# A change to a kernel

A Trainium2 kernel in raw Bass. Each change is traced through the code before it is run; then its result is given, and at the end why.

## The inputs

From the reference program:

~~~python
D_MODEL = 1024
BATCH = 1
SEQ = 512
DEPTH = 1
DEC_BATCH = 8
DEC_SEQ = 8
PAST_LEN = 1024
PAGE_SIZE = 128
MIX_WIDTH = D_MODEL
ATTN_WIDTH = MIX_WIDTH // 2
LRU_WIDTH = MIX_WIDTH - ATTN_WIDTH
N_HEADS = 4
V_DIM = ATTN_WIDTH // N_HEADS
QK_DIM = V_DIM // 2
N_LRU_BLOCKS = 8
LRU_BLOCK = LRU_WIDTH // N_LRU_BLOCKS
CONV_W = 4
LRU_C = 8.0
IN_WIDTH = 3 * ATTN_WIDTH + 2 * LRU_WIDTH
N_GROUPS = 4
EXPERTS_PER_GROUP = 8
N_EXPERTS = N_GROUPS * EXPERTS_PER_GROUP
TOP_K = 2
D_EXPERT = D_MODEL // 4
Q_BLOCK = 128
LN_EPS = 1e-5
DEEPNORM_ALPHA = (2 * DEPTH) ** 0.25
DEEPNORM_BETA = (8 * DEPTH) ** -0.25
kernel_name = 'hymba_diffattn_rglru_hmoe_step'
F32 = jnp.float32
~~~

The reference program's inputs, by name, type and shape:

~~~text
x_prompt: float32 [1, 512, 1024]
x_sample: float32 [8, 8, 1024]
cache_k: float32 [1, 80, 128, 4, 128]
cache_v: float32 [1, 80, 128, 4, 128]
state_h: float32 [1, 8, 512]
state_conv: float32 [1, 8, 3, 512]
page_table: int32 [8, 8]
w_in: float32 [1, 1024, 2560]
lambda_q1: float32 [1, 64]
lambda_k1: float32 [1, 64]
lambda_q2: float32 [1, 64]
lambda_k2: float32 [1, 64]
subln_g: float32 [1, 128]
conv_w: float32 [1, 4, 512]
conv_b: float32 [1, 512]
w_rg_a: float32 [1, 8, 64, 64]
b_rg_a: float32 [1, 8, 64]
w_rg_x: float32 [1, 8, 64, 64]
b_rg_x: float32 [1, 8, 64]
lru_lambda: float32 [1, 512]
w_out: float32 [1, 1024, 1024]
ln1_g: float32 [1, 1024]
ln1_b: float32 [1, 1024]
w_group_router: float32 [1, 1024, 4]
b_group_router: float32 [1, 4]
w_expert_router: float32 [1, 1024, 32]
b_expert_router: float32 [1, 32]
w_gate_e: float32 [1, 32, 1024, 256]
w_up_e: float32 [1, 32, 1024, 256]
w_down_e: float32 [1, 32, 256, 1024]
ln2_g: float32 [1, 1024]
ln2_b: float32 [1, 1024]
~~~

## The kernel

This version passes the check below. Parts that the changes do not touch are left out, as marked.

~~~python
from contextlib import ExitStack
import concourse.bass as bass
from concourse import mybir
F32, I32 = mybir.dt.float32, mybir.dt.int32
BF16, F16 = mybir.dt.bfloat16, mybir.dt.float16
ALU, ACT, AX = mybir.AluOpType, mybir.ActivationFunctionType, mybir.AxisListType
P = 128
D, SEQ, NB, SD, PAST, PAGE = 1024, 512, 8, 8, 1024, 128
NPG = PAST // PAGE
TS = NB * SD
T = SEQ + TS
NT = (T + P - 1) // P
KD = D // P
NH, W = 4, 512
IN_W = 5 * W
NBLK, BLK = 8, 64
HALF = T // 2
XSEG = SEQ + 3
SSEG = SD + 3
XLW = XSEG + NB * SSEG
NG, EPG, NE, FE = 4, 8, 32, 256
CAP = 64
RING = 3
FIRST_X = 3
PAIR0 = NE // 2
PAIRS = PAIR0 + 9
NPAIR = PAIRS + 1
ROUND0, ROUNDS = PAIR0 // RING, PAIRS // RING
TAB0 = 2 * RING * (ROUND0 - 1)
NEXTRA = 2 * PAIRS - NE
I_PAIRS, I_TAB = 0, 1
I_FULL = I_TAB + 2 * PAIRS - TAB0
I_REST, I_PREV = I_FULL + 1, I_FULL + RING
MOREQ = 8
SPARE = 2048
ALPHA, EPS, LRU_C = 2.0 ** 0.25, 1e-5, 8.0
LAM_INIT = 0.8 - 0.6
NEG = -1e30
GUW, DW = 2 * KD * FE, 2 * D
TILEW = GUW + DW
A_XT = 0
A_V = 0
A_XL = 4608
A_LRU = A_XL + 4 * XLW + 4
A_TMP = A_XL
A_KT, A_PE, A_PT, A_V1 = A_XL, A_XL + 4 * 1152, A_XL + 6 * 1152, A_XL + 7 * 1152
A_VN = 18560
A_BD = A_VN + NT * W
A_STG = A_BD + 2 * 4 * P
A_MSK = A_STG + 4 * W
A_WIN = 2 * 2 * TILEW
A_CAT = A_WIN + 2 * KD * W
A_KN = A_CAT + KD * T
A_QD = A_KN + NH * T
A_MOE = RING * 2 * TILEW
A_X1T = A_MOE
A_QZ = A_QD + NB * NH * 32
A_RT = A_X1T + KD * T
A_X = A_QZ + NH * 2 * SEQ
A_MORE = A_X - 4 * D
A_LN = A_X + NT * D
A_SM = A_LN + 2 * D
A_END = 53180
DVE_SUMS = 2
def build(nc, A, O):
    es = ExitStack()
    with es:
        def sem(name):
            return es.enter_context(nc.semaphore(name))
        arena = es.enter_context(nc.sbuf_tensor("arena", [P, A_END], F32))
        ps = es.enter_context(nc.psum_tensor("ps", [P, 8, 512], F32))
        x1_dram = nc.dram_tensor("x1_rows", (2 * T, D), F32, kind="Internal").ap()
        y_rows = nc.dram_tensor("y_rows", (2 * T, D), F32, kind="Internal").ap()
        def area(at, *dims):
            n = 1
            for d in dims:
                n *= d
            v = arena[:, at:at + n]
            if len(dims) == 2:
                v = v.rearrange("p (a b) -> p a b", b=dims[1])
            if len(dims) == 3:
                v = v.rearrange("p (a b c) -> p a b c", b=dims[1], c=dims[2])
            return v
        top = [A_SM]
        def small(*dims):
            n = 1
            for d in dims:
                n *= d
            at = top[0]
            top[0] += n
            assert top[0] <= A_END, top[0]
            return area(at, *dims)
        rtop = [A_RT]
        def rtemp(*dims):
            n = 1
            for d in dims:
                n *= d
            at = rtop[0]
            rtop[0] += n
            assert rtop[0] <= A_X, rtop[0]
            return area(at, *dims)
# ... lines 102 to 112 left out
        A_SPARE = A_X
# ... lines 114 to 128 left out
        wT = [area(A_TMP + 6 * SEQ + i * SEQ, SEQ) for i in range(2)]
        assert A_TMP + 8 * SEQ <= A_V1 and A_V1 + NPG * W <= A_VN and A_LRU + 20 * T <= A_VN
        def pages(*parts):
            return [area(at + g * W, W) for at, n in parts for g in range(n)]
        kpages = [pages((A_WIN + NPG * W, 8)), pages((A_QZ + NH * SEQ, 4), (A_V1 + NPG * W, 3), (A_BD + W, 1)), pages((A_WIN, 8))]
        vpages = [pages((A_V1, 8)), pages((A_V, 8)), pages((A_KN, 4), (A_VN, 4))]
        assert A_V1 + (NPG + 3) * W <= A_VN and 4 * W <= NH * T and A_QZ + NH * SEQ + 4 * W <= A_X
        kT = area(A_KT, NH, 1152)
        pes = [area(A_QZ, 9, P), area(A_STG + W, 9, P)]
        assert A_QZ + 1152 <= A_QZ + NH * SEQ and W + 1152 <= 4 * W
        pT = area(A_PT, 9, P)
        osm = [area(A_STG + i * P, P) for i in range(2)]
        oTs = area(A_STG + 2 * P, NB, 32)
        oTq = area(A_STG + 2 * W, NB, 32)
        oTr = area(A_STG + 3 * W, NB, 32)
        wout = area(A_WIN, KD, D)
        x1T = area(A_X1T, KD, T)
        xg = [area(A_MOE, D), area(A_MORE, D), area(A_MORE + D, D)]
        xTm = area(A_MOE + D, KD, P)
        sg = [area(A_MOE + 2 * D + i * P, P) for i in range(2)]
        hid = [area(A_MOE + 2 * D + (2 + i) * P, P) for i in range(2)]
        hT = [area(A_MOE + 2 * D + (4 + i) * P, P) for i in range(2)]
        ysb = [area(at, D) for at in (A_MOE + 2 * D + 6 * P, A_MORE + 2 * D, A_MORE + 3 * D)]
        assert A_MOE + 2 * D + 6 * P + 2 * W <= A_MORE
        yg = area(0, NT, 2, D)
        diag = area(A_MOE, 2 * NT, P)
        out2 = area(2 * NT * D, NT, D)
        sqr = area(3 * NT * D, 2, D)
        assert (3 * NT + 2) * D <= A_MOE
        ident = small(P)
        qcur = small(NH, 32)
        prm = small(4, 40)
        ends = small(4, 36)
        cl = small(4, 4)
        g08 = small(1)
        lex = small(4, 1)
        parti, partf = small(1).bitcast(I32), small(1)
        sc = small(32)
        mx, sm, rc = small(2, 2, NH), small(2, 2, NH), small(2, 2, NH)
        st = small(12)
        mv = small(NT, 2)
# ... lines 170 to 174 left out
        icur, jcur = small(RING).bitcast(I32), small(RING).bitcast(I32)
        wgt = small(2, NT)
        nhalf = small(NT)
        pw = small(NT)
        ssum, nmean, ssq, rstd2 = [small(NT) for _ in range(4)]
        eps2 = small(1)
        wr, rbias = rtemp(KD, NG + NE), rtemp(NG + NE)
        run, more, before, upto = rtemp(NE), rtemp(NE), rtemp(NE), rtemp(NE)
# ... lines 183 to 190 left out
        L = rtemp(NT, NG + NE)
# ... lines 192 to 202 left out
        at = A_X1T + 2 * NT * P
        assert A_MOE + D <= at
        pairoh = area(at, 2 * NT, NPAIR)
        cmp8 = area(at + 2 * NT * NPAIR, 2 * NT, NPAIR)
# ... lines 207 to 209 left out
        at = A_RT - NEXTRA * (NE + 1)
        assert at >= A_MOE + 2 * D + 6 * P + 2 * W
        xsel, xexp = area(at, NEXTRA, NE), area(at + NEXTRA * NE, NEXTRA)
        assert RING == 3 and I_PREV < 48 and 2 * T // (CAP + 1) <= NEXTRA
        s_x = [sem(f"x_in{t}") for t in range(NT)]; s_win0 = sem("w_in_first_half"); s_win = [sem(f"w_in{i}") for i in range(2)]
        s_par = sem("params_in"); s_bdin = sem("gate_blocks_in"); s_pt = sem("page_table_in")
# ... lines 216 to 240 left out
        s_x1d = sem("x1_stored"); s_x1t = sem("x1_transposed"); s_x1e = [sem(f"x1T_half{i}") for i in range(2)]
        s_lgt = sem("logits_psum")
        s_ln2 = sem("ln2_params_in")
        s_re = sem("route_exp_in"); s_rx = sem("route_exp"); s_oh = sem("choice_onehots"); s_rk = sem("ranks_psum")
        s_ab = sem("slot_onehots"); s_tab = sem("slot_table_psum"); s_idx = sem("slot_table_ready"); s_xinfo = sem("further_experts"); s_info = sem("routing_done")
        s_wgu = [[sem(f"w_gate_up{i}_{u}") for u in range(2)] for i in range(RING)]
        s_wd = [[sem(f"w_down{i}_{u}") for u in range(2)] for i in range(RING)]
        s_wsp = sem("spare_slot_weights");
        s_gi = sem("gather_index"); s_gx = [sem(f"rows_gathered{i}") for i in range(RING)]; s_xt = sem("rows_transposed")
        s_xa = sem("xTm_half0"); s_xd = sem("xTm_half1")
        s_gu = [sem(f"gate_up{i}") for i in range(2)]; s_sg = [sem(f"silu{i}") for i in range(2)]
        s_h = [sem(f"hidden{i}") for i in range(2)]; s_ht = [sem(f"hidden_T{i}") for i in range(2)]
        s_hc = [sem(f"hT_ready{i}") for i in range(2)]; s_y = sem("down")
        s_yc = sem("y_copied"); s_yd = [sem(f"y_stored{i}") for i in range(RING)]
        s_yi = sem("store_index")
        s_diag = sem("weights_on_diagonals"); s_yw = sem("rows_weighed")
        s_yg = [sem(f"y_gathered{i}") for i in range(NT)]
        s_mv2 = sem("ln2_mean"); s_sq2 = sem("ln2_squares")
        s_turn = sem("pool_turns"); s_sturn = sem("sync_turns")
        s_fin = sem("result_ready"); s_res = sem("result_stored")
        def rows(t):
            return P if t < NT - 1 else TS
        XL, GL, Q, K_, V_ = 3, 4, 0, 1, 2
        ORDER = [XL, Q, K_, V_, GL]
        w_in = A["w_in"][0]
        STEPS = []
        for i in range(NT - 1):
            n = min(NH, W // ((i + 1) * P))
            STEPS += [(i, range(h, h + n)) for h in range(0, NH, n)]
        ends_tile = [max(n for n, (j, _) in enumerate(STEPS) if j == i) for i in range(NT - 1)]
        def tile_ended(n, after):
            return ends_tile.index(n - after) if n - after in ends_tile else None
        def moe_pairs(engine):
            return engine.value_load(info[0:1, I_PAIRS:I_PAIRS + 1], min_val=PAIR0, max_val=PAIRS)
        def full_rounds(engine, further=0):
            return engine.value_load(info[0:1, I_FULL:I_FULL + 1], min_val=ROUND0, max_val=(PAIRS - further) // RING)
        def moe_size(engine):
            return full_rounds(engine), [engine.value_load(info[0:1, I_REST + n:I_REST + n + 1], min_val=0, max_val=1) for n in range(RING - 1)]
        block = es.enter_context(nc.Block())
        @block.sync
        def _(sp):
            def load_x(t):
                if t < NT - 1:
                    sp.dma_start(x[:, t, :], A["x_prompt"][0, t * P:(t + 1) * P, :]).then_inc(s_x[t], 16)
                else:
                    sp.dma_start(x[0:TS, t, :], A["x_sample"].rearrange("b s d -> (b s) d")).then_inc(s_x[t], 16)
            def load_w(n, cols, done):
                src = w_in[:, ORDER[n] * W:(ORDER[n] + 1) * W].rearrange("(k p) n -> p k n", p=P)
                sp.dma_start(win[n % 2][:, :, cols], src[:, :, cols]).then_inc(done, 16)
# ... lines 290 to 303 left out
            def keys(b):
                at = [sp.value_load(ptab[0:1, bass.ds(b * NPG + g, 1)], min_val=0, max_val=n_phys - 1) for g in range(NPG)]
                if b == 0:
                    sp.wait_ge(s_pj, 25)
                elif b == 1:
                    sp.wait_ge(s_ends, 1)
                elif b == 2:
                    sp.wait_ge(s_pj, 33)
                else:
                    sp.wait_ge(s_ktp[1], 4 * (b - 2))
                for g in range(NPG):
                    sp.dma_start(kpages[b % 3][g], ck[bass.ds(at[g] * PAGE, PAGE), :]).then_inc(s_kin[b % 3], 16)
# ... lines 316 to 330 left out
            def load_gate_up(e, at, done):
                sp.dma_start(arena[:, at:at + GUW // 2], wg[bass.ds(e * D, D), :].rearrange("(p k) f -> p (k f)", p=P)).then_inc(done, 16)
                sp.dma_start(arena[:, at + GUW // 2:at + GUW], wu[bass.ds(e * D, D), :].rearrange("(p k) f -> p (k f)", p=P)).then_inc(done, 16)
            def load_down(e, at, done):
                sp.dma_start(area(at, 2, D), wd[bass.ds(e * FE, FE), :].rearrange("(a p) d -> p a d", p=P)).then_inc(done, 16)
# ... lines 336 to 350 left out
            def next_pair(prev, slot, expert, parts=(0, 1)):
                experts = [expert(u) for u in range(2)]
                for u in parts:
                    sp.wait_ge(s_gu[u], RING * prev + slot + 1)
                    sp.sem_inc(s_sturn, 1)
                    load_gate_up(experts[u], (2 * slot + u) * TILEW, s_wgu[slot][u])
                for u in parts:
                    sp.wait_ge(s_y, RING * prev + slot + 1)
                    sp.sem_inc(s_sturn, 1)
                    load_down(experts[u], (2 * slot + u) * TILEW + GUW, s_wd[slot][u])
# ... lines 361 to 371 left out
            def from_table(prev, slot):
                next_pair(prev, slot, lambda u: sp.value_load(
                    info[0:1, bass.ds(2 * RING * (prev - (ROUND0 - 2)) + 2 * slot + u + I_TAB, 1)], min_val=0, max_val=NE - 1))
# ... lines 375 to 377 left out
            with sp.Fori(ROUND0 - 2, sp.value_load(info[0:1, I_PREV:I_PREV + 1], min_val=ROUND0 - 1, max_val=ROUNDS - 1)) as prev:
                for slot in range(RING):
                    from_table(prev, slot)
            for slot in range(RING - 1):
                with sp.If(rest[slot] > 0):
                    from_table(sp.value_load(info[0:1, I_PREV:I_PREV + 1], min_val=ROUND0 - 1, max_val=(PAIRS - slot - 1) // RING - 1), slot)
            sp.dma_start(x[:, 0:NT - 1, :], x1_dram[0:SEQ].rearrange("(t p) d -> p t d", p=P)).then_inc(s_ln2, 16)
            sp.dma_start(x[0:TS, NT - 1, :], x1_dram[SEQ:T]).then_inc(s_ln2, 16)
            sp.dma_start(lng, A["ln2_g"][0:1, :].to_broadcast([P, D])).then_inc(s_ln2, 16)
            sp.dma_start(lnb, A["ln2_b"][0:1, :].to_broadcast([P, D])).then_inc(s_ln2, 16)
            for slot in range(RING):
                sp.wait_ge(s_yd[slot], 16 * full + 16 * rest[slot] if slot < RING - 1 else 16 * full)
            sp.sem_inc(s_sturn, 1)
            for t in range(NT):
                r = rows(t)
                sp.dma_start(yg[0:r, t], y_rows.rearrange("(k n) d -> n k d", k=2)[t * P:t * P + r]).then_inc(s_yg[t], 16)
            for t in range(NT):
                sp.wait_ge(s_fin, t + 1)
                if t < NT - 1:
                    sp.dma_start(O["y_prompt"][0, t * P:(t + 1) * P, :], out2[:, t, :]).then_inc(s_res, 16)
                else:
                    sp.dma_start(O["y_sample"].rearrange("b s d -> (b s) d"), out2[0:TS, t, :]).then_inc(s_res, 16)
            sp.wait_ge(s_res, 16 * NT)
        @block.gpsimd
        def _(q):
            def pool_link(ins, state=[0]):
                state[0] += 1
                ins.then_inc(s_pch, 1)
                q.wait_ge(s_pch, state[0])
            g = nc.gpsimd
            pool_link(g.memset(ident, 0.0))
            g.affine_select(out=ident, in_=ident, compare_op=ALU.not_equal, fill=1.0, base=0,
                            pattern=[[-1, P]], channel_multiplier=1).then_inc(s_cst, 1)
            g.memset(rows_in, 0.0).then_inc(s_cst, 1)
# ... lines 412 to 440 left out
            def values(b, ready):
                at = [q.value_load(ptab[0:1, bass.ds(b * NPG + g, 1)], min_val=0, max_val=n_phys - 1) for g in range(NPG)]
                ready()
                for g_ in range(NPG):
                    q.dma_start(vpages[b % 3][g_], cv[bass.ds(at[g_] * PAGE, PAGE), :]).then_inc(s_vin[b % 3], 16)
            for t in range(NT):
# ... lines 447 to 449 left out
                else:
                    dst = O["k_sample"][0].rearrange("b s h d -> (b s) (h d)")
                q.dma_start(dst, kstage[0:rows(t), t % 2, :]).then_inc(s_kout[t % 2], 16)
            q.wait_ge(s_pev[0], 26)
            q.wait_ge(s_pev[1], 24)
# ... lines 455 to 458 left out
            def row_scale(i):
                q.wait_ge(s_var, i + 1)
                g.tensor_tensor(ss, ss, nhalf[:, 0:NH], ALU.pow).then_inc(s_rs, 1)
# ... lines 462 to 470 left out
            def query(b):
                q.wait_ge(s_sc, b)
                q.wait_ge(s_cst, 3)
                g.tensor_copy(qcur, qd[:, b, :, :] if isinstance(b, int) else
                              arena[:, bass.ds(A_QD + b * (NH * 32), NH * 32)].rearrange("p (h c) -> p h c", h=NH)).then_inc(s_qc, 1)
# ... lines 476 to 483 left out
            def tails_free():
                q.wait_ge(s_pvp, len(STEPS))
                q.wait_ge(s_dc, 2)
                q.wait_ge(s_out, 16 * 6)
# ... lines 488 to 499 left out
            def gather(slot, j):
                if isinstance(j, int):
                    q.sem_inc(s_gi, 1)
                    rows_at = idx[:, j:j + 1]
                else:
                    g.tensor_copy(icur[:, slot:slot + 1], idx[:, bass.ds(j, 1)]).then_inc(s_gi, 1)
                    q.wait_ge(s_gi, j + 1)
                    rows_at = icur[:, slot:slot + 1]
                q.sem_inc(s_turn, 1)
                q.indirect_dma_start(out=xg[slot], out_offset=None, in_=x1_dram, in_offset=bass.IndirectOffsetOnAxis(ap=rows_at, axis=0),
                                     bounds_check=2 * T - 1, oob_is_err=False).then_inc(s_gx[slot], 16)
            def next_gather(prev, slot):
                q.wait_ge(s_xt, 2 * (RING * prev + slot) + 2)
                q.wait_ge(s_gx[slot], 16 * prev + 16)
                q.wait_ge(s_info, 1)
                gather(slot, RING * prev + RING + slot)
            def store(r, slot):
# ... lines 517 to 528 left out
                q.indirect_dma_start(out=y_rows, out_offset=bass.IndirectOffsetOnAxis(ap=rows_at, axis=0), in_=ysb[slot], in_offset=None,
                                     bounds_check=2 * T - 1, oob_is_err=False).then_inc(s_yd[slot], 16)
            gather(0, 0)
            q.wait_ge(s_info, 1)
# ... lines 533 to 536 left out
            def last_full(further):
                return q.value_load(info[0:1, I_PREV:I_PREV + 1], min_val=ROUND0 - 1, max_val=(PAIRS - further) // RING - 1)
# ... lines 539 to 554 left out
        def o_transpose(pe, i):
            pe.wait_ge(s_on, i + 1)
            if i:
                pe.wait_ge(s_oe, i)
            for h in range(NH):
                last = nc.tensor.transpose(ps[:, 7, h * P:(h + 1) * P], osb[i % 2][:, h, :], ident)
            last.then_inc(s_ot, 1)
        @block.tensor
        def _(pe):
            mm, tr = nc.tensor.matmul, nc.tensor.transpose
            pe.wait_ge(s_cst, 1)
            def x_transpose(t):
                pe.wait_ge(s_x[t], 16)
                for half in range(2):
                    if t:
                        pe.wait_ge(s_xe[half], t)
                    for kk in range(4):
                        k = 4 * half + kk
                        last = tr(ps[:, 4 + half, kk * P:kk * P + rows(t)], x[0:rows(t), t, k * P:(k + 1) * P], ident[0:rows(t), 0:rows(t)])
                    last.then_inc(s_xtp, 1)
# ... lines 575 to 577 left out
            def bank_free():
                n = unit[0]
                unit[0] += 1
                if n >= 2:
                    pe.wait_ge(s_pev[n % 2], 2 * (n // 2))
                return 2 * (n % 2)
            def k_rows(t):
                if t >= 2:
                    pe.wait_ge(s_kc, t - 1)
                for h in range(NH):
                    last = tr(ps[0:rows(t), 4 + t % 2, h * P:(h + 1) * P], kTn[:, h, t * P:t * P + rows(t)], ident)
                last.then_inc(s_kt, 1)
# ... lines 590 to 647 left out
            def gate_half(c):
                m, h = c // 2, c % 2
                if c == 0:
                    pe.wait_ge(s_win[0], 80)
                else:
                    pe.wait_ge(s_pev[1], 24 + c)
                for k in range(KD):
                    last = mm(ps[:, 5, 0:HALF], win[0][:, k, m * P:(m + 1) * P], xT[:, k, h * HALF:(h + 1) * HALF], start=k == 0, stop=k == KD - 1)
                last.then_inc(s_pj, 1)
            def ends_rows():
                pe.wait_ge(s_pev[1], 32)
                pe.wait_ge(s_ends, 1)
                for t in range(4):
                    last = tr(ps[0:36, 5, t * P:(t + 1) * P], ends[:, t, :], ident)
                last.then_inc(s_endp, 1)
            def scores(n):
                i, heads = STEPS[n]
                w = (i + 1) * P
                if n >= 2:
                    pe.wait_ge(s_exp, n - 1)
                for j, h in enumerate(heads):
                    for m in range(2):
                        half = slice(64 * m, 64 * m + 64)
                        last = mm(ps[:, 2 * (n % 2) + m, j * w:(j + 1) * w], qs[half, h, i * P:(i + 1) * P], kTn[half, h, 0:w], start=True, stop=True)
                last.then_inc(s_sp, 1)
            def transposes(n):
                i, heads = STEPS[n]
                pe.wait_ge(s_w, n + 1)
                if n:
                    pe.wait_ge(s_wc, n)
                for kt in range(len(heads) * (i + 1)):
                    last = tr(ps[:, 4, kt * P:(kt + 1) * P], wdiff[n % 2][:, kt * P:(kt + 1) * P], ident)
                last.then_inc(s_wt, 1)
            def values(n):
                i, heads = STEPS[n]
                pe.wait_ge(s_wc, n + 1)
                if heads[0] == 0 and i:
                    pe.wait_ge(s_oc, i)
                for j, h in enumerate(heads):
                    for kt in range(i + 1):
                        at = j * (i + 1) + kt
                        last = mm(ps[:, 6, h * P:(h + 1) * P], wT[n % 2][:, at * P:(at + 1) * P], vn[:, kt, h * P:(h + 1) * P],
                                  start=kt == 0, stop=kt == i)
                last.then_inc(s_pvp, 1)
# ... lines 692 to 709 left out
            pe.wait_ge(s_wc, len(STEPS))
            def keys_transpose(b, u, g, first=False):
                if g == 0:
                    pe.wait_ge(s_kin[b % 3], 16 * NPG * (b // 3 + 1))
                if not (first and g < 2):
                    pe.wait_ge(s_ktc[g % 2], 4 * b + g // 2)
                for h in range(NH):
                    last = tr(ps[:, 3 + g % 2, h * P:(h + 1) * P], kpages[b % 3][g][:, h * P:(h + 1) * P], ident)
                last.then_inc(s_ktp[g % 2], 1)
            def sample_scores(b):
                pe.wait_ge(s_qc, b + 1)
                pe.wait_ge(s_exs, b)
                pe.wait_ge(s_cst, 3)
                for c in range(3):
                    pe.wait_ge(s_ktc[0], 4 * b + (2, 3, 4)[c])
                    pe.wait_ge(s_ktc[1], 4 * b + (1, 3, 4)[c])
                    for h in range(NH):
                        last = mm(ps[32 * h:32 * h + 32, c, 0:384], qcur[:, h, :], kT[:, h, c * 384:(c + 1) * 384], start=True, stop=True)
                last.then_inc(s_sc, 1)
            def probs_transpose(b, u, grp):
                k0, k1 = ((0, 4), (4, 8), (8, 9))[grp]
                if grp == 0:
                    pe.wait_ge(s_exs, b + 1)
                if grp == 2:
                    pe.wait_ge(s_pta, 2 * b + 1)
                for kt in range(k0, k1):
                    last = tr(ps[:, 5 + grp % 2, (kt - k0) * P:(kt - k0 + 1) * P], pes[u][:, kt, :], ident)
                last.then_inc(s_ptp, 1)
# ... lines 738 to 750 left out
            def combine(b, u):
                pe.wait_ge(s_os, b + 1)
                if not (isinstance(b, int) and b == 0):
                    pe.wait_ge(s_oct, b)
                mm(ps[:, 7, 256:288], osm[u], sel, start=True, stop=True).then_inc(s_cmb, 1)
            def sample(b, u, first=False, last=False):
                if not last:
                    keys_transpose(b + 1, 1 - u, 0)
# ... lines 759 to 783 left out
            def first_tile(half):
                ks = range(KD // 2 * half, KD // 2 * (half + 1))
                pe.wait_ge(s_wo[half], 16)
                for h in range(2):
                    for k in ks:
                        last = mm(ps[:, 3 + h, :], cat[:, k, 0:P], wout[:, k, h * W:(h + 1) * W], start=k == 0, stop=k == KD - 1)
                return last
# ... lines 791 to 799 left out
            def squares():
                pe.wait_ge(s_lc, 5)
                pe.wait_ge(s_sq, 1)
                mm(ps[:, 6, 0:NB * 32], ones, oTq.rearrange("p b c -> p (b c)"), start=True, stop=True).then_inc(s_sqm, 1)
            def x1_transpose(t):
                pe.wait_ge(s_x1, t + 1)
                for half in range(2):
                    if t:
                        pe.wait_ge(s_x1e[half], t)
                    for kk in range(4):
                        k = 4 * half + kk
                        last = tr(ps[:, 4 + half, kk * P:kk * P + rows(t)], x[0:rows(t), t, k * P:(k + 1) * P], ident[0:rows(t), 0:rows(t)])
                    last.then_inc(s_x1t, 1)
            def logits(t):
                if t == 0:
                    pe.wait_ge(s_rt, 64)
                for h in range(2):
                    pe.wait_ge(s_x1e[h], t + 1)
                for k in range(KD):
                    last = mm(ps[0:rows(t), 6, t * 36:t * 36 + 36], x1T[:, k, t * P:t * P + rows(t)], wr[:, k, :], start=k == 0, stop=k == KD - 1)
                last.then_inc(s_lgt, 1)
# ... lines 821 to 848 left out
            def keep_running(n):
                for _ in range(n):
                    mm(ps[:, 7, :], ident, lnb[:, 0:W], start=True, stop=True)
            keep_running(7)
            pe.wait_ge(s_oh, 1)
            for t in range(NT):
                mm(ps[:, 1, 0:NE], ones16, counts[:, t * NE:(t + 1) * NE], start=t == 0, stop=t == NT - 1)
            for b in (0, 3):
                mm(ps[:, b, 0:NT * NE], tri16, counts, start=True, stop=False)
                for t in range(1, NT):
                    last = mm(ps[:, b, t * NE:NT * NE], ones16, counts[:, 0:(NT - t) * NE], start=False, stop=b == 0 and t == NT - 1)
                if b == 0:
                    last.then_inc(s_rk, 1)
            for t in range(NT):
                last = mm(ps[:, 3, t * NE:(t + 1) * NE], ones16[0:1, :], exp64[0:1, :], start=False, stop=t == NT - 1)
            last.then_inc(s_rk, 1)
            keep_running(5)
            for n in range(2 * NT):
                pe.wait_ge(s_ab, n // NT + 1)
                last = mm(ps[:, 2, 0:NPAIR], posoh[:, n, :], pairrow[:, n, :], start=n == 0, stop=n == 2 * NT - 1)
            last.then_inc(s_tab, 1)
            keep_running(5)
            def rows_transpose(r, slot):
                pe.wait_ge(s_gx[slot], 16 * r + 16)
                for half in range(2):
                    for kk in range(4):
                        k = 4 * half + kk
                        last = tr(ps[:, 2 + half, kk * P:(kk + 1) * P], xg[slot].rearrange("p (c k) -> p k c", k=KD)[:, k, :], ident)
                    last.then_inc(s_xt, 1)
            rows_transpose(0, 0)
            def pair(r, slot):
                j = RING * r + slot
                pe.wait_ge(s_xa, j + 1)
                pe.wait_ge(s_xd, j + 1)
                spare = isinstance(j, int) and j == RING
                at = [A_SPARE if spare and u == 0 else (2 * slot + u) * TILEW for u in range(2)]
                for u in range(2):
                    if spare and u == 0:
                        pe.wait_ge(s_wsp, 48)
                    else:
                        pe.wait_ge(s_wgu[slot][u], 32 * r + 32)
                    gu = area(at[u], 2, KD, FE)
                    pe.wait_ge(s_info, 1)
                    for k in range(KD):
                        for fh in range(2):
                            last = mm(ps[fh * 64:fh * 64 + 64, u, 0:256], xTm[:, k, u * CAP:(u + 1) * CAP], gu[:, :, k, fh * P:(fh + 1) * P],
                                      start=k == 0, stop=k == KD - 1)
                    last.then_inc(s_gu[u], 1)
                def hidden_transpose(u):
                    pe.wait_ge(s_h[u], j + 1)
                    tr(ps[:, (4, 7)[u], 0:P], hid[u], ident).then_inc(s_ht[u], 1)
                hidden_transpose(0)
                rows_transpose(r if slot < RING - 1 else r + 1, (slot + 1) % RING)
                hidden_transpose(1)
                for u in range(2):
                    pe.wait_ge(s_hc[u], j + 1)
                    if not (spare and u == 0):
                        pe.wait_ge(s_wd[slot][u], 16 * r + 16)
                dn = [area(at[u] + GUW, 2, D) for u in range(2)]
                if not (isinstance(j, int) and j == 0):
                    pe.wait_ge(s_yc, j)
                pe.wait_ge(s_info, 1)
                for fh in range(2):
                    for dh in range(2):
                        for u in range(2):
                            last = mm(ps[u * 64:u * 64 + 64, 5 + dh, :], hT[u][:, fh * CAP:(fh + 1) * CAP], dn[u][:, fh, dh * W:(dh + 1) * W],
                                      start=fh == 0, stop=fh == 1)
                last.then_inc(s_y, 1)
            for r in range(2):
                for slot in range(RING):
                    pair(r, slot)
            full, rest = moe_size(pe)
            with pe.Fori(2, full) as r:
                for slot in range(RING):
                    pair(r, slot)
            for slot in range(RING - 1):
                with pe.If(rest[slot] > 0):
                    pair(full_rounds(pe, slot + 1), slot)
            pe.wait_ge(s_diag, 1)
            for _ in range(10):
                mm(ps[:, 7, :], ident, diag[:, 0:4, :].rearrange("p a b -> p (a b)"), start=True, stop=True)
            for t in range(DVE_SUMS, NT):
                r = rows(t)
                pe.wait_ge(s_yg[t], 16)
                if t >= DVE_SUMS + 2:
                    pe.wait_ge(s_mv2, t - 1)
                for h in range(2):
                    for k in range(2):
                        last = mm(ps[0:r, 2 * (t % 2) + h, :], diag[0:r, k * NT + t, 0:r], yg[0:r, t, k, h * W:(h + 1) * W], start=k == 0, stop=k == 1)
                last.then_inc(s_yw, 1)
        @block.scalar
        def _(act):
            a = nc.scalar
            def x_half(t, half, dst, src_sem, count, done):
                act.wait_ge(src_sem, count)
                a.copy(dst[:, 4 * half:4 * half + 4, t * P:t * P + rows(t)],
                       ps[:, 4 + half, :].rearrange("p (k c) -> p k c", k=4)[:, :, 0:rows(t)]).then_inc(done, 1)
            for t in range(NT):
                x_half(t, 1, xT, s_xtp, 2 * t + 2, s_xe[1])
            act.wait_ge(s_win[1], 16)
            act.dma_start(ptab[0:1, 0:NB * NPG], A["page_table"].rearrange("b n -> (b n)").unsqueeze(0)).then_inc(s_pt, 16)
            for n, name in enumerate(("lambda_q1", "lambda_k1", "lambda_q2", "lambda_k2")):
                act.dma_start(lamv[:, n, :], A[name][0:1, :].to_broadcast([P, BLK])).then_inc(s_ln1, 16)
            act.dma_start(g08, A["subln_g"][0].unsqueeze(1)).then_inc(s_ln1, 16)
# ... lines 953 to 976 left out
            for t in range(4):
                a.activation(th[:, t, :], rg[:, t, :], ACT.Tanh, scale=cl[:, t, 0:1]).then_inc(s_th, 1)
                act.wait_ge(s_th, 2 * t + 1)
                a.activation(rg[:, t, :], rg[:, t, :], ACT.Exp, scale=cl[:, t, 0:1]).then_inc(s_th, 1)
            unit = 16
            for m in range(4):
# ... lines 983 to 990 left out
            for t in range(NT):
# ... lines 992 to 1000 left out
                if t >= 2:
                    act.wait_ge(s_kout[t % 2], 16 * (t // 2))
                a.copy(kstage[0:rows(t), t % 2, :], ps[0:rows(t), 4 + t % 2, :]).then_inc(s_kc, 1)
            act.wait_ge(s_dc, 1)
            a.activation(sc[:, 4:6], sc[:, 0:2], ACT.Exp).then_inc(s_lex, 1)
            def gate_half_out(c):
                if c == 0:
                    act.wait_ge(s_ends, 1)
                act.wait_ge(s_pj, 26 + c)
                a.copy(glr[:, c // 2, c % 2 * HALF:(c % 2 + 1) * HALF], ps[:, 5, 0:HALF]).then_inc(s_pev[1], 1)
            def ends_rows_out():
                act.wait_ge(s_endp, 1)
                a.copy(ends_out[0:36, :], ps[0:36, 5, :]).then_inc(s_endc, 1)
            def gelu():
                act.wait_ge(s_pev[1], 32)
                a.activation(glr, glr, ACT.Gelu_apprx_tanh).then_inc(s_gelu, 1)
            def exps(n):
                i, heads = STEPS[n]
                w = (i + 1) * P
                act.wait_ge(s_mxp, n + 1)
                if n >= 2:
                    act.wait_ge(s_w, n - 1)
                for m in range(2):
                    for j in range(len(heads)):
                        last = a.activation(pexp[n % 2][:, m, j * w:(j + 1) * w], ps[:, 2 * (n % 2) + m, j * w:(j + 1) * w], ACT.Exp,
                                            bias=mx[:, n % 2, m, j:j + 1], accum_out=sm[:, n % 2, m, j:j + 1])
                last.then_inc(s_exp, 1)
            def o_out(i):
                act.wait_ge(s_ot, i + 1)
                a.activation(cat[:, 0:NH, i * P:(i + 1) * P], ps[:, 7, :].rearrange("p (h c) -> p h c", h=NH), ACT.Copy,
                             scale=g08[:, 0:1]).then_inc(s_oe, 1)
            def weights_out(n):
                i, heads = STEPS[n]
                w = len(heads) * (i + 1) * P
                act.wait_ge(s_wt, n + 1)
                if n >= 2:
                    act.wait_ge(s_pvp, n - 1)
                a.copy(wT[n % 2][:, 0:w], ps[:, 4, 0:w]).then_inc(s_wc, 1)
# ... lines 1039 to 1062 left out
            def probs(b, grp):
                act.wait_ge(s_ptp, 3 * b + grp + 1)
                act.wait_ge(s_cst, 3)
                act.wait_ge(s_pvs, b)
                k0, k1 = ((0, 4), None, (8, 9))[grp]
                a.copy(pT[:, k0:k1, :], ps[:, 5, 0:(k1 - k0) * P].rearrange("p (k c) -> p k c", c=P)).then_inc(s_pta, 1)
            def keys_out(b, g):
                act.wait_ge(s_ktp[0], 4 * b + g // 2 + 1)
                act.wait_ge(s_sc, b)
                a.copy(kT[:, :, g * P:(g + 1) * P], ps[:, 3, :].rearrange("p (h c) -> p h c", h=NH)).then_inc(s_ktc[0], 1)
            def sample(b, u, last=False):
                if not last:
                    keys_out(b + 1, 0)
                act.wait_ge(s_mxs, b + 1)
                a.activation(pes[u].rearrange("p (c k) j -> p c (k j)", c=3), ps[:, 0:3, 0:384], ACT.Exp,
                             bias=coef[:, u:u + 1], accum_out=coef[:, 2 + u:3 + u]).then_inc(s_exs, 1)
                if last:
                    gelu()
# ... lines 1081 to 1091 left out
            for b in range(1, NB - 1):
                sample(b, b % 2)
            sample(NB - 1, 1, last=True)
            act.wait_ge(s_sq, 2)
            a.activation(oTr, oTr, ACT.Sqrt).then_inc(s_srs, 1)
            def x1_half(t):
                x_half(t, 1, x1T, s_x1t, 2 * t + 2, s_x1e[1])
# ... lines 1099 to 1110 left out
            def x_rows(j):
                act.wait_ge(s_xt, 2 * j + 1)
                act.wait_ge(s_info, 1)
                a.copy(xTm[:, 0:4, :].rearrange("p k c -> p (k c)"), ps[:, 2, :]).then_inc(s_xa, 1)
            x_rows(0)
            def pair(r, slot):
                j = RING * r + slot
                for u in range(2):
                    act.wait_ge(s_gu[u], j + 1)
                    a.activation(sg[u], ps[:, u, 0:P], ACT.Silu).then_inc(s_sg[u], 1)
                x_rows(j + 1)
                act.wait_ge(s_y, j + 1)
                if not isinstance(r, int):
                    act.wait_ge(s_yd[slot], 16 * r)
                act.wait_ge(s_info, 1)
                a.copy(ysb[slot], ps[:, 5:7, :].rearrange("p a b -> p (a b)")).then_inc(s_yc, 1)
            for slot in range(RING):
                pair(0, slot)
            with act.Fori(1, full) as r:
                for slot in range(RING):
                    pair(r, slot)
            for slot in range(RING - 1):
                with act.If(rest[slot] > 0):
                    pair(full_rounds(act, slot + 1), slot)
            for t in range(NT):
                r = rows(t)
                act.wait_ge(s_mv2, t + 1)
                a.activation(sqr[0:r, t % 2, :], x[0:r, t, :], ACT.Square, bias=nmean[0:r, t:t + 1], accum_out=ssq[0:r, t:t + 1]).then_inc(s_sq2, 1)
                act.wait_ge(s_sq2, 2 * t + 1)
                a.activation(rstd2[0:r, t:t + 1], ssq[0:r, t:t + 1], ACT.Sqrt, scale=1.0 / D, bias=eps2[0:r, :]).then_inc(s_sq2, 1)
        @block.vector
        def _(dve):
            v = nc.vector
            cnt = [0]
            def link(ins):
                cnt[0] += 1
                ins.then_inc(s_ch, 1)
                dve.wait_ge(s_ch, cnt[0])
            def x_half(t, dst, src_sem, count, done):
                dve.wait_ge(src_sem, count)
                v.tensor_copy(dst[:, 0:4, t * P:t * P + rows(t)],
                              ps[:, 4, :].rearrange("p (k c) -> p k c", k=4)[:, :, 0:rows(t)]).then_inc(done, 1)
            for t in range(NT):
                x_half(t, xT, s_xtp, 2 * t + 1, s_xe[0])
# ... lines 1155 to 1246 left out
            def maxima(n):
                i, heads = STEPS[n]
                w = len(heads) * (i + 1) * P
                dve.wait_ge(s_sp, n + 1)
                sps = ps[:, 2 * (n % 2):2 * (n % 2) + 2, 0:w].rearrange("p m (h c) -> p m h c", h=len(heads))
                diagonal = sps[:, :, :, i * P:]
                link(v.tensor_tensor(diagonal, diagonal, dmask.unsqueeze(1).unsqueeze(1).broadcast_to([P, 2, len(heads), P]), ALU.add))
                link(v.tensor_reduce(mx[:, n % 2, :, 0:len(heads)], sps, AX.X, ALU.max, negate=True))
                dve.sem_inc(s_mxp, 1)
# ... lines 1256 to 1271 left out
            def squares(i):
                dve.wait_ge(s_oc, i + 1)
                link(v.tensor_tensor(osq, osb[i % 2], osb[i % 2], ALU.mult))
                link(v.tensor_reduce(ss, osq, AX.X, ALU.add))
                v.tensor_scalar(ss, ss, 1.0 / P, EPS, ALU.mult, ALU.add).then_inc(s_var, 1)
            def norm(i):
                dve.wait_ge(s_rs, i + 1)
                v.tensor_tensor(osb[i % 2], osb[i % 2], ss.unsqueeze(2).broadcast_to([P, NH, P]), ALU.mult).then_inc(s_on, 1)
# ... lines 1280 to 1298 left out
            PER = 2
            def chain(b, ins):
                step[0] += 1
                ins.then_inc(s_sch, 1)
                dve.wait_ge(s_sch, PER * b + (step[0] - 1) % PER + 1)
            def keys_out(b, g):
                dve.wait_ge(s_ktp[1], 4 * b + g // 2 + 1)
                dve.wait_ge(s_sc, b)
                v.tensor_copy(kT[:, :, g * P:(g + 1) * P], ps[:, 4, :].rearrange("p (h c) -> p h c", h=NH)).then_inc(s_ktc[1], 1)
            def combined_out(b):
                dve.wait_ge(s_cmb, b + 1)
                dve.wait_ge(s_cst, 3)
                v.tensor_copy(oTs[:, b, :], ps[:, 7, 256:288]).then_inc(s_oct, 1)
            def normalised(b, u):
                dve.wait_ge(s_pvs, b + 1)
                dve.wait_ge(s_cst, 3)
                v.tensor_scalar(osm[u], ps[:, 7, 0:P], sc[:, 10 + u:11 + u], None, ALU.mult).then_inc(s_os, 1)
            def sample(b, u, first=False, last=False):
                dve.wait_ge(s_sc, b + 1)
                dve.wait_ge(s_cst, 3)
# ... lines 1319 to 1321 left out
                dve.wait_ge(s_cst, 3)
                v.tensor_reduce(coef[:, u:u + 1], ps[:, 0:3, 0:384], AX.XY, ALU.max, negate=True).then_inc(s_mxs, 1)
                if not last:
                    keys_out(b + 1, 1)
# ... lines 1326 to 1375 left out
            def stats(t, done):
                r = rows(t)
                v.bn_stats(st[0:r, 0:6], x[0:r, t, 0:512])
                link(v.bn_stats(st[0:r, 6:12], x[0:r, t, 512:D]))
                link(v.bn_aggr(mv[0:r, t, :], st[0:r, :]))
                v.tensor_scalar(pw[0:r, t:t + 1], mv[0:r, t, 1:2], EPS, None, ALU.add).then_inc(done, 1)
# ... lines 1382 to 1418 left out
            def over(ap, m):
                return ap.unsqueeze(2).broadcast_to([P, ap.shape[1], m])
            def under(ap, n):
                return ap.unsqueeze(1).broadcast_to([P, n, ap.shape[1]])
            def first_max(src, n, out_max, onehot, tmp, first):
                link(v.tensor_reduce(out_max, src, AX.X, ALU.max))
                link(v.tensor_tensor(tmp, src, over(out_max, n), ALU.is_equal))
                link(v.tensor_scalar(tmp, tmp, -1000.0, None, ALU.mult))
                link(v.tensor_tensor(tmp, tmp, under(io128f[:, 0:n], NT), ALU.add))
                link(v.tensor_reduce(first, tmp, AX.X, ALU.min))
                link(v.tensor_tensor(onehot, tmp, over(first, n), ALU.is_equal))
# ... lines 1430 to 1474 left out
            link(v.tensor_tensor(m1, m1, m2, ALU.mult))
            link(v.reciprocal(wgt[:, 0, :], m1))
            link(v.tensor_tensor(wgt[:, 1, :], wgt[:, 0, :], rexp[:, :, NG], ALU.mult))
            size = cmp8.rearrange("p a b -> p (a b)")
            evens, third = size[:, 0:PAIRS - PAIR0], size[:, 16:20]
# ... lines 1480 to 1495 left out
            def x_rows(j):
                dve.wait_ge(s_xt, 2 * j + 2)
                dve.wait_ge(s_info, 1)
                v.tensor_copy(xTm[:, 4:8, :].rearrange("p k c -> p (k c)"), ps[:, 3, :]).then_inc(s_xd, 1)
# ... lines 1500 to 1502 left out
            link(v.tensor_scalar(xexp, xexp, float(NE - 1), None, ALU.min))
            link(v.tensor_copy(info[:, I_TAB + NE - TAB0:I_FULL], xexp))
            dve.sem_inc(s_xinfo, 1)
            with dve.Fori(0, pairs) as j:
                for u in range(2):
                    dve.wait_ge(s_sg[u], j + 1)
                    v.tensor_tensor(hid[u], ps[:, u, P:2 * P], sg[u], ALU.mult).then_inc(s_h[u], 1)
                dve.wait_ge(s_ht[0], j + 1)
                v.tensor_copy(hT[0], ps[:, 4, 0:P]).then_inc(s_hc[0], 1)
                x_rows(j + 1)
                dve.wait_ge(s_ht[1], j + 1)
                v.tensor_copy(hT[1], ps[:, 7, 0:P]).then_inc(s_hc[1], 1)
            dve.wait_ge(s_y, pairs)
            dve.wait_ge(s_xa, pairs + 1)
            for n in range(2 * NT):
                last = v.tensor_scalar(diag[:, n, :], ident, wgt[:, n // NT, n % NT:n % NT + 1], None, ALU.mult)
            last.then_inc(s_diag, 1)
            dve.wait_ge(s_ln2, 64)
            link(v.tensor_scalar(x[:, 0:DVE_SUMS, :], x[:, 0:DVE_SUMS, :], ALPHA, None, ALU.mult))
            link(v.memset(eps2, EPS))
            def centre(t):
                r = rows(t)
                last = v.tensor_scalar(nmean[0:r, t:t + 1], ssum[0:r, t:t + 1], -1.0 / D, None, ALU.mult)
                last.then_inc(s_mv2, 1)
            def gain(t):
                r = rows(t)
                dve.wait_ge(s_mv2, t + 1)
                link(v.scalar_tensor_tensor(out=out2[0:r, t, :], in0=x[0:r, t, :], scalar=nmean[0:r, t:t + 1], in1=lng[0:r, :], op0=ALU.add, op1=ALU.mult))
            def close(t):
                r = rows(t)
                dve.wait_ge(s_sq2, 2 * t + 2)
                link(v.reciprocal(rstd2[0:r, t:t + 1], rstd2[0:r, t:t + 1]))
                v.scalar_tensor_tensor(out=out2[0:r, t, :], in0=out2[0:r, t, :], scalar=rstd2[0:r, t:t + 1], in1=lnb[0:r, :],
                                       op0=ALU.mult, op1=ALU.add).then_inc(s_fin, 1)
            for t in range(NT):
                r = rows(t)
                if t < DVE_SUMS:
                    dve.wait_ge(s_yg[t], 16)
                    for k in range(2):
                        link(v.scalar_tensor_tensor(out=x[:, t, :], in0=yg[:, t, k, :], scalar=wgt[:, k, t:t + 1], in1=x[:, t, :],
                                                    op0=ALU.mult, op1=ALU.add, accum_out=ssum[:, t:t + 1] if k else None))
                else:
                    dve.wait_ge(s_yw, t - DVE_SUMS + 1)
                    link(v.scalar_tensor_tensor(out=x[0:r, t, :], in0=x[0:r, t, :], scalar=ALPHA,
                                                in1=ps[0:r, 2 * (t % 2):2 * (t % 2) + 2, :].rearrange("p a b -> p (a b)"),
                                                op0=ALU.mult, op1=ALU.add, accum_out=ssum[0:r, t:t + 1]))
                centre(t)
                if t:
                    close(t - 1)
                gain(t)
            close(NT - 1)
_INS = ['x_prompt', 'x_sample', 'cache_k', 'cache_v', 'state_h', 'state_conv', 'page_table',
        'w_in', 'lambda_q1', 'lambda_k1', 'lambda_q2', 'lambda_k2', 'subln_g',
        'conv_w', 'conv_b', 'w_rg_a', 'b_rg_a', 'w_rg_x', 'b_rg_x', 'lru_lambda', 'w_out',
        'ln1_g', 'ln1_b', 'w_group_router', 'b_group_router', 'w_expert_router', 'b_expert_router',
        'w_gate_e', 'w_up_e', 'w_down_e', 'ln2_g', 'ln2_b']
_OUTS = [('y_prompt', (1, SEQ, D)), ('y_sample', (NB, SD, D)),
         ('k_prompt', (1, 1, SEQ, NH, P)), ('v_prompt', (1, 1, SEQ, NH, P)),
         ('h_prompt', (1, 1, W)), ('conv_prompt', (1, 1, 3, W)),
         ('k_sample', (1, NB, SD, NH, P)), ('v_sample', (1, NB, SD, NH, P)),
         ('h_sample', (1, NB, W)), ('conv_sample', (1, NB, 3, W))]
def kernel(**inputs):
    import numpy as _np
    import concourse.bacc as _bacc
    from concourse import mybir as _mybir
    from concourse.bass_utils import run_bass_kernel_spmd as _run
    nc = _bacc.Bacc("TRN2", target_bir_lowering=False, num_devices=1)
    arrays, ins, outs = {}, {}, {}
    for name in _INS:
        a = _np.ascontiguousarray(inputs[name])
        arrays[f"in_{name}_dram"] = a
        ins[name] = nc.dram_tensor(f"in_{name}_dram", a.shape, _mybir.dt.from_np(a.dtype), kind="ExternalInput").ap()
    for name, shape in _OUTS:
        outs[name] = nc.dram_tensor(f"out_{name}_dram", shape, _mybir.dt.float32, kind="ExternalOutput").ap()
# ... lines 1577 to 1580 left out
~~~

## The check

Each version is built for the chip and then run in the instruction-level simulator with its race detector on. The run must end, and the outputs must be finite and agree with the reference within bounds. A version can fail by a data race, a semaphore race, a deadlock, NaN or inf, wrong values, a read of memory that it has not written, or a refusal by the build. The simulator fills memory that was never written with NaN and refuses most reads of bytes that still belong to an earlier tile. The race detector takes semaphore waits and drains, with what follows from them, as order. Queue order serves between TensorE's matmuls and transposes, except in the row-tile case below; on another engine it does not order a compute instruction's write after an earlier compute instruction's read, whatever the distance. It also counts as data races, when nothing orders them, two engines on one PSUM bank and 32-partition quadrant, reads included; two matmuls from different row tiles of one tiling mode into one bank and quadrant; and two Pool instructions in which different Q7 cores both read or both write the same 16 partitions, the cores being counted from each operand's start partition. A wait on an engine's compute instruction covers its earlier compute instructions. Most reads of SBUF or PSUM bytes last written under another tensor's name are refused, padding included.

## Change 1, to the kernel above

~~~diff
--- before.py
+++ after.py
@@ -62,6 +62,7 @@
 A_SM = A_LN + 2 * D
 A_END = 53180
 DVE_SUMS = 2
+SUM_BANKS = {2: (0, 1), 3: (2, 3), 4: (4, 7)}
 def build(nc, A, O):
     es = ExitStack()
     with es:
@@ -151,7 +152,7 @@
         ysb = [area(at, D) for at in (A_MOE + 2 * D + 6 * P, A_MORE + 2 * D, A_MORE + 3 * D)]
         assert A_MOE + 2 * D + 6 * P + 2 * W <= A_MORE
         yg = area(0, NT, 2, D)
-        diag = area(A_MOE, 2 * NT, P)
+        diag, adiag = area(A_MOE, 2 * NT, P), area(A_MOE + 2 * NT * P, P)
         out2 = area(2 * NT * D, NT, D)
         sqr = area(3 * NT * D, 2, D)
         assert (3 * NT + 2) * D <= A_MOE
@@ -253,7 +254,7 @@
         s_hc = [sem(f"hT_ready{i}") for i in range(2)]; s_y = sem("down")
         s_yc = sem("y_copied"); s_yd = [sem(f"y_stored{i}") for i in range(RING)]
         s_yi = sem("store_index")
-        s_diag = sem("weights_on_diagonals"); s_yw = sem("rows_weighed")
+        s_diag = sem("weights_on_diagonals"); s_yw = sem("rows_weighed"); s_sum = sem("row_sums"); s_yk = sem("first_choice_rows")
         s_yg = [sem(f"y_gathered{i}") for i in range(NT)]
         s_mv2 = sem("ln2_mean"); s_sq2 = sem("ln2_squares")
         s_turn = sem("pool_turns"); s_sturn = sem("sync_turns")
@@ -390,7 +391,11 @@
             sp.sem_inc(s_sturn, 1)
             for t in range(NT):
                 r = rows(t)
-                sp.dma_start(yg[0:r, t], y_rows.rearrange("(k n) d -> n k d", k=2)[t * P:t * P + r]).then_inc(s_yg[t], 16)
+                if t == 0:
+                    sp.dma_start(yg[:, 0, 0, :], y_rows[0:P]).then_inc(s_yk, 16)
+                    sp.dma_start(yg[:, 0, 1, :], y_rows[T:T + P]).then_inc(s_yg[0], 16)
+                else:
+                    sp.dma_start(yg[0:r, t], y_rows.rearrange("(k n) d -> n k d", k=2)[t * P:t * P + r]).then_inc(s_yg[t], 16)
             for t in range(NT):
                 sp.wait_ge(s_fin, t + 1)
                 if t < NT - 1:
@@ -925,16 +930,20 @@
                 with pe.If(rest[slot] > 0):
                     pair(full_rounds(pe, slot + 1), slot)
             pe.wait_ge(s_diag, 1)
-            for _ in range(10):
+            pe.wait_ge(s_ln2, 64)
+            for _ in range(3):
                 mm(ps[:, 7, :], ident, diag[:, 0:4, :].rearrange("p a b -> p (a b)"), start=True, stop=True)
+            for t in range(DVE_SUMS, NT):
+                for h in range(2):
+                    mm(ps[0:rows(t), SUM_BANKS[t][h], :], adiag[0:rows(t), 0:rows(t)], x[0:rows(t), t, h * W:(h + 1) * W], start=True, stop=False)
+            for _ in range(3):
+                mm(ps[:, 6, :], ident, diag[:, 0:4, :].rearrange("p a b -> p (a b)"), start=True, stop=True)
             for t in range(DVE_SUMS, NT):
                 r = rows(t)
                 pe.wait_ge(s_yg[t], 16)
-                if t >= DVE_SUMS + 2:
-                    pe.wait_ge(s_mv2, t - 1)
                 for h in range(2):
                     for k in range(2):
-                        last = mm(ps[0:r, 2 * (t % 2) + h, :], diag[0:r, k * NT + t, 0:r], yg[0:r, t, k, h * W:(h + 1) * W], start=k == 0, stop=k == 1)
+                        last = mm(ps[0:r, SUM_BANKS[t][h], :], diag[0:r, k * NT + t, 0:r], yg[0:r, t, k, h * W:(h + 1) * W], start=False, stop=k == 1)
                 last.then_inc(s_yw, 1)
         @block.scalar
         def _(act):
@@ -1134,6 +1143,13 @@
                     pair(full_rounds(act, slot + 1), slot)
             for t in range(NT):
                 r = rows(t)
+                if t >= DVE_SUMS:
+                    lo, hi = SUM_BANKS[t]
+                    act.wait_ge(s_yw, t - DVE_SUMS + 1)
+                    a.activation(x[0:r, t, :].rearrange("p (a b) -> p a b", b=W), ps[0:r, lo:hi + 1:hi - lo, :], ACT.Copy,
+                                 accum_out=ssum[0:r, t:t + 1]).then_inc(s_sum, 1)
+                    act.wait_ge(s_sum, t - DVE_SUMS + 1)
+                    a.activation(nmean[0:r, t:t + 1], ssum[0:r, t:t + 1], ACT.Copy, scale=-1.0 / D).then_inc(s_mv2, 1)
                 act.wait_ge(s_mv2, t + 1)
                 a.activation(sqr[0:r, t % 2, :], x[0:r, t, :], ACT.Square, bias=nmean[0:r, t:t + 1], accum_out=ssq[0:r, t:t + 1]).then_inc(s_sq2, 1)
                 act.wait_ge(s_sq2, 2 * t + 1)
@@ -1515,8 +1531,8 @@
             dve.wait_ge(s_y, pairs)
             dve.wait_ge(s_xa, pairs + 1)
             for n in range(2 * NT):
-                last = v.tensor_scalar(diag[:, n, :], ident, wgt[:, n // NT, n % NT:n % NT + 1], None, ALU.mult)
-            last.then_inc(s_diag, 1)
+                v.tensor_scalar(diag[:, n, :], ident, wgt[:, n // NT, n % NT:n % NT + 1], None, ALU.mult)
+            v.tensor_scalar(adiag, ident, ALPHA, None, ALU.mult).then_inc(s_diag, 1)
             dve.wait_ge(s_ln2, 64)
             link(v.tensor_scalar(x[:, 0:DVE_SUMS, :], x[:, 0:DVE_SUMS, :], ALPHA, None, ALU.mult))
             link(v.memset(eps2, EPS))
@@ -1534,21 +1550,20 @@
                 link(v.reciprocal(rstd2[0:r, t:t + 1], rstd2[0:r, t:t + 1]))
                 v.scalar_tensor_tensor(out=out2[0:r, t, :], in0=out2[0:r, t, :], scalar=rstd2[0:r, t:t + 1], in1=lnb[0:r, :],
                                        op0=ALU.mult, op1=ALU.add).then_inc(s_fin, 1)
-            for t in range(NT):
-                r = rows(t)
-                if t < DVE_SUMS:
-                    dve.wait_ge(s_yg[t], 16)
-                    for k in range(2):
-                        link(v.scalar_tensor_tensor(out=x[:, t, :], in0=yg[:, t, k, :], scalar=wgt[:, k, t:t + 1], in1=x[:, t, :],
-                                                    op0=ALU.mult, op1=ALU.add, accum_out=ssum[:, t:t + 1] if k else None))
-                else:
-                    dve.wait_ge(s_yw, t - DVE_SUMS + 1)
-                    link(v.scalar_tensor_tensor(out=x[0:r, t, :], in0=x[0:r, t, :], scalar=ALPHA,
-                                                in1=ps[0:r, 2 * (t % 2):2 * (t % 2) + 2, :].rearrange("p a b -> p (a b)"),
-                                                op0=ALU.mult, op1=ALU.add, accum_out=ssum[0:r, t:t + 1]))
+            for t in range(DVE_SUMS):
+                for k in range(2):
+                    if t == 0 and k == 0:
+                        dve.wait_ge(s_yk, 16)
+                    else:
+                        dve.wait_ge(s_yg[t], 16)
+                    link(v.scalar_tensor_tensor(out=x[:, t, :], in0=yg[:, t, k, :], scalar=wgt[:, k, t:t + 1], in1=x[:, t, :],
+                                                op0=ALU.mult, op1=ALU.add, accum_out=ssum[:, t:t + 1] if k else None))
                 centre(t)
                 if t:
                     close(t - 1)
+                gain(t)
+            for t in range(DVE_SUMS, NT):
+                close(t - 1)
                 gain(t)
             close(NT - 1)
 _INS = ['x_prompt', 'x_sample', 'cache_k', 'cache_v', 'state_h', 'state_conv', 'page_table',
~~~

### Trace

1. The diff, hunk by hunk.
- `SUM_BANKS` maps tiles 2, 3, 4 to PSUM banks (0,1), (2,3), (4,7).
- `adiag` is a new area of P words at `A_MOE + 2 * NT * P`, that is A_MOE+1280..1408.
- New semaphores are `s_sum` and `s_yk`.
- SP splits the y load of tile 0 into two DMAs, on `s_yk` and `s_yg[0]`.
- PE adds a wait on `s_ln2`, runs three warm-up matmuls into bank 7, six ALPHA·x matmuls, three warm-up matmuls into bank 6, then the weighed sums with `start=False`. The `s_mv2` wait goes.
- ACT takes over the PSUM evacuation, `ssum` and `nmean` for tiles 2 to 4, and now increments `s_mv2`.
- DVE writes `adiag`, and its loop is split at `DVE_SUMS`.

2. SP hunk. The old view `"(k n) d -> n k d"` with k=2 over 2T rows puts choice 0 of tile 0 in rows 0..127 and choice 1 in rows T..T+127. The new lines read `y_rows[0:P]` and `y_rows[T:T + P]`, the same rows, each 128×1024. Both come after the `s_yd` waits. DVE waits `s_yk` 16 for k=0 and `s_yg[0]` 16 for k=1; each semaphore gets one DMA, so 16 means the whole transfer. The split is sound.

3. `adiag`: is anyone still using words 1280..1408 of A_MOE? They lie in `xTm` (1024..2048), first half, which ACT writes in `x_rows` and PE reads in `pair`. DVE has waited `s_y` for `pairs`, after every PE read of the last pair, and `s_xa` for `pairs + 1`, which covers ACT's last write. `diag` ends at 1280, so no overlap. The increment on `s_diag` sits on the last DVE instruction, and a wait on it covers the ten before. PE waits `s_diag` before the first read. Closed.

4. x as a moving operand: tiles 2, 3 and 64 rows of tile 4 come from the first two DMAs on `s_ln2`. Four DMAs of 16 make 64, so only the total proves any one; PE waits 64. DVE's scaling by ALPHA touches `x[:, 0:2, :]` only, so PE's tiles are not scaled twice. Shapes: `adiag[0:64, 0:64]` with `x[0:64, 4, 512 columns]` gives `ps[0:64, bank, :]`, one bank wide. Values: ALPHA·x + w0·y0 + w1·y1, as before.

5. Accumulation. Tile 2: banks 0 and 1 each get a `start=True` matmul, then two with `start=False`. Tile 3 does so in 2 and 3. Tile 4 uses banks 4 and 7, quadrants 0 and 1. Could a warm-up clear the bits of an open group? Bank 7's three warm-ups precede tile 4's first matmul on the same queue, and the later warm-ups are in bank 6, where no group lives. As the Trainium skill's page on PSUM has it, `first_mm` clears only the bank it writes. The sums survive. K=64 and K=128 matmuls both begin at row 0, so no two row tiles of one mode meet.

6. Are the sum banks free of readers when PE first writes?
- Banks 0, 1: ACT's Silu reads precede `s_sg`, on which DVE waited; DVE's product reads precede `s_diag`.
- Bank 2: ACT's last `x_rows` is covered by DVE's `s_xa` wait.
- Bank 3: read by DVE itself.
- Banks 4, 7: DVE's `hT` copies, before `s_diag`.
All reach PE through `s_diag`.

7. Bank 6 is the remaining one: `mm(ps[:, 6, :], ident, ...)`. Who read it last? ACT, in `pair`: `a.copy(ysb[slot], ps[:, 5:7, :]...).then_inc(s_yc, 1)`, banks 5 and 6, all 128 partitions. PE's guard inside the pairs is `pe.wait_ge(s_yc, j)`, run in pair j, covering copies 0..j−1. Take 16 pairs: pair 15 waits `s_yc` 15, writes banks 5 and 6 and raises `s_y` to 16. ACT then waits `s_y` 16 and makes copy 15, which takes `s_yc` to 16. Does PE wait for 16 anywhere before the warm-up? No printed line does.

8. Does it follow through another path?
- `s_diag`: DVE waits `s_y` = pairs and `s_xa` = pairs+1. ACT raises `s_xa` in `x_rows(j + 1)`, which stands before `act.wait_ge(s_y, j + 1)` and the copy. So `s_xa` says nothing of copy 15.
- `s_ln2`: SP issues those four DMAs right after the last `from_table`, whose waits are `s_gu` and `s_y` for the previous round. Its `s_yd` waits, which would imply the Pool stores and so the copies, stand after those DMAs.
- `s_yg[t]`: implies `s_yd`, but PE waits for it only after the three bank-6 matmuls.
- The bank-7 and ALPHA·x matmuls carry no wait.
So ACT's read of bank 6 and PE's write of bank 6 are unordered, in all four quadrants. The old warm-up used bank 7 only, and sums went to banks 0 to 3, so bank 6 is newly touched here. The Trainium skill's PSUM page says the hardware does not arbitrate such a meeting. It may also change the last pair's y rows if the write comes early; eleven DVE instructions and the `s_ln2` latency make that a matter of timing, but elapsed time is not order.

9. Remaining: the ACT evacuation. `ps[0:r, lo:hi + 1:hi - lo, :]` gives banks 0:2:1, 2:4:1 and 4:8:3, hence (4,7); a [r, 2, 512] fp32 read into x, same shape. ACT may read PSUM. `accum_out` over two free dims sums the 1024 elements, as the sampled softmax does over 3×384. ACT waits `s_yw` 1, 2, 3, each from the last matmul of its tile. `nmean` reads `ssum` behind `s_sum` 1, 2, 3. Sound.

10. `s_mv2` has two sources now. DVE gives 1 and 2 in `centre(0)`, `centre(1)`. ACT has waited for 1 and 2 at t=0 and 1 before its own increments to 3, 4, 5. No wait can be met by different increments. DVE's `gain(2)` waits 3, which covers x, `ssum` and `nmean` from ACT.

11. Cycles: PE no longer waits on `s_mv2`; ACT at t=2 needs `s_yw`, which needs `s_yg[2]` from SP; DVE's `close(1)` needs `s_sq2` 4 from ACT at t=1, before that. At the end `close(4)` needs `s_sq2` 10, which ACT reaches. No cycle.

12. Weighing: arithmetic, new semaphores and operand shapes hold. One fault stands, certain by order whatever the schedule: PE's second warm-up into bank 6 against ACT's last `ysb` copy. The expected result is a data race reported on that PSUM bank.

Verdict before the run: it fails with a data race (chance of passing: 6 in 100).

### Result

The version failed with a data race.

~~~text
PsumBankConflict: PSUM bank conflict (core 0): PE WRITE(ps) and the earlier Activation READ(ps) both use PSUM bank 6, partitions 0-31, and nothing orders them: the earlier instruction is Activation instruction #274 and engine PE is only synchronized with Activation instructions through #273.
Prior Instruction I-6705 : ACT TensorCopy wait:S[routing_done]>=1 out=[dt.float32@arena_set+42752:[[53180, 128], [1, 1024]]] in=[dt.float32@ps_set+2560:[[4096, 128], [1, 1024]]]  update:S[y_copied]++1
Current Instruction I-6047 :  PE Matmult out=[dt.float32@ps_set+3072:[[4096, 128], [1, 512]]] in=[dt.float32@arena_set+36864:[[53180, 128], [1, 512]], dt.float32@arena_set+51968:[[53180, 128], [1, 128]]] start_tensor_calc=True stop_tensor_calc=True tile_size=(128, 128) tile_position=(0, 0) 
~~~

## Trying a fix

Steps 7 and 8 found it: bank 6 is `ps_set+3072`; ACT I-6705 (#274) is the last `ysb` copy, while PE I-6047 is covered only through #273. The warm-up needs a wait on `s_yc` for all pairs. Banks 0 to 4 and 7 hold open sums, and bank 5 has the same reader.

~~~diff
--- before.py
+++ after.py
@@ -937,4 +937,5 @@
                 for h in range(2):
                     mm(ps[0:rows(t), SUM_BANKS[t][h], :], adiag[0:rows(t), 0:rows(t)], x[0:rows(t), t, h * W:(h + 1) * W], start=True, stop=False)
+            pe.wait_ge(s_yc, RING * full + rest[0] + rest[1])
             for _ in range(3):
                 mm(ps[:, 6, :], ident, diag[:, 0:4, :].rearrange("p a b -> p (a b)"), start=True, stop=True)
~~~

Every pair increments `s_yc` once, and PE and ACT run the same rounds, so `RING * full + rest[0] + rest[1]` is the final count and puts the last copy before bank 6 is written. That copy needs only `s_y` and earlier stores, so no cycle arises. The risks are the register expression with three loaded values, whose shape SP's `s_yd` wait nearly matches, and a fault hidden behind this one in the ACT evacuation. Both look small. Chance of passing: 86 in 100.

The patched version passed the check.

The run confirms that a wait for the last `s_yc` cures the fault; it was not run on a chip. Fillers in bank 7 before tile 4's group would need no new wait. "needs only `s_y` and earlier stores" is false: it also waits for `s_info`. That ACT runs PE's pair count rests on left-out lines.

## Why change 1 failed

The rule is the checker's: two engines on one bank and quadrant need an order, and the Trainium skill's PSUM page gives the chip's side. Before the change no PE line after the pairs wrote bank 6; the fillers used bank 7 and the sums banks 0 to 3, whose readers in the pairs `s_diag` covers, and the removed wait on `s_mv2` ordered tile 4's reuse of banks 0 and 1.

On a chip an overlap raises PSUM_COLLISION and can spoil the read, and an early write would replace the last pair's result. The copy may be held by `s_yd`, so nothing bounds it; whether the two would meet in time is not run.

The trace in hindsight. Steps 7 and 8 decided it and hold. Step 7's 16 pairs is an assumed example: the printed output start, 42752, equals A_MORE + 2048, which is `ysb[1]`, so the reported copy belongs to a slot 1 pair, not to pair 15 in slot 0. The argument is the same for either. The patched version keeps the bank split, both groups of fillers, the sums moved to ACT, `s_yk` and `adiag`; its pass bears out steps 2 to 6 and 9 to 11 for the check only.

To carry over. When filler matmuls move to another PSUM bank, find the last read or write of that bank by each other engine and show that the waits before the filler cover it, directly or through other engines; a semaphore which that engine raised before the access, such as `s_xa` here, does not.
